# A change to a kernel

A Trainium2 kernel in Tile for eight cores. Each change is traced through the code before it is run; then its result is given, and at the end why.

## The inputs

From the reference program:

~~~python
D_MODEL = 2048
BATCH = 1
SEQ = 256
DEPTH = 1
CHUNK = 64
EPS = 1e-6
A_WIDTH = D_MODEL
A_GROUPS = 8
A_GROUP_W = A_WIDTH // A_GROUPS
A_BLOCK = 128
B_HEAD_DIM = 128
B_HEADS = D_MODEL // B_HEAD_DIM
KV_LATENT = D_MODEL // 4
IDX_HEADS = D_MODEL // 128
IDX_DIM = 64
TOPK_MAX = 256
Q_BLOCK = 128
D_FF = ((8 * D_MODEL + 3 * 256 - 1) // (3 * 256)) * 256
SPLIT_SIZES = (2 * A_WIDTH, B_HEADS * B_HEAD_DIM, KV_LATENT, IDX_HEADS * IDX_DIM, IDX_DIM, IDX_HEADS, 2 * D_MODEL)
N_IN = 2 * A_WIDTH + B_HEADS * B_HEAD_DIM + KV_LATENT + IDX_HEADS * IDX_DIM + IDX_DIM + IDX_HEADS + 2 * D_MODEL
kernel_name = "hybrid_gmlp_dsa_block"
_first_inputs = setup_float32
_narrow_inputs = setup_float32
~~~

## The kernel

This version passes the check below. Parts that the changes do not touch are left out, as marked.

~~~python
import numpy as np
import concourse.bass as bass
import concourse.tile as tile
from concourse import mybir
BF = mybir.dt.bfloat16
F32 = mybir.dt.float32
ACT = mybir.ActivationFunctionType
ALU = mybir.AluOpType
AX = mybir.AxisListType
PEE = mybir.EngineType.PE
PLE = mybir.EngineType.Pool
SPE = mybir.EngineType.SP
C8 = ("core_a", "core_b", "hbm")
NEG = -1.0e30
GONE = -3.0e38
G = [list(range(8))]
EPS = 1e-6
def input_shard_spec():
    return {
        "a_ln_g": (None, C8),
        "a_ln_b": (None, C8),
        "a_w_s": (None, C8, None, None),
# ... lines 23 to 49 left out
def kernel(tc, ins, outs):
# ... lines 51 to 53 left out
    t_d = nc.inline_tensor(t_np, name="tbl")
    id_d = nc.inline_tensor(np.eye(128).astype(ml_dtypes.bfloat16), name="idt")
    adm_d = nc.inline_tensor(adm_np, name="admt")
    with (
        tc.sbuf_pool(name="const", bufs=1) as cp,
        tc.sbuf_pool(name="wts", bufs=1) as wp,
        tc.sbuf_pool(name="acts", bufs=1) as ap,
        tc.sbuf_pool(name="tmp", bufs=2) as tp,
        tc.psum_pool(name="ps", bufs=1) as pp,
    ):
        ea = ap.tile([128, 2, 2048], BF, name="ea")
        eb = ap.tile([128, 2, 8, 256], BF, name="eb")
        ec = ap.tile([128, 2, 8, 256], BF, name="ec")
        ed = ap.tile([128, 2, 8, 256], BF, name="ed")
        qi = cp.tile([128, 8, 32], F32, name="qi")
        kT = cp.tile([128, 8, 32], F32, name="kT")
        cT = cp.tile([128, 8, 128], BF, name="cT")
        vsa = cp.tile([128, 8, 2, 2], F32, name="vsa")
        bias = cp.tile([128, 2, 256], BF, name="bias")
        hst = cp.tile([128, 8, 2], F32, name="hst")
        s_all = cp.tile([128, 2, 8], F32, name="s_all")
        css = cp.tile([128, 8, 1], F32, name="css")
        shared = [ea, eb, ec, ed, qi, kT, cT, vsa, bias, hst, s_all, css]
        with tc.collective(replica_groups=G, shared_outs=[t[:] for t in shared], sems=29) as cc:
            with tc.manual_schedule(engines={PEE, PLE, SPE, mybir.EngineType.DVE, mybir.EngineType.Activation}):
                _body(tc, nc, ins, outs[0], cc, cp, wp, ap, tp, pp, shared, t_d, id_d, adm_d)
def _body(tc, nc, ins, out, cc, cp, wp, ap, tp, pp, shared, t_d, id_d, adm_d):
    V, S, PE, GP, SY = nc.vector, nc.scalar, nc.tensor, nc.gpsimd, nc.sync
    ea, eb, ec, ed, qi, kT, cT, vsa, bias, hst, s_all, css = shared
    x = ins["x"]
    wv = ins["w_in"][0].rearrange("(k p) n -> p k n", p=128)
    SYNC = mybir.DependencyInfo(mybir.DependencyClass.Sync, mybir.DependencyReason.DATA)
    sems = list(cc.sems)
    def exch(dst, src, pat, kind="repeat", **kw):
        sem = sems.pop(0)
        kw[kind] = pat
        inc = cc.remote_dma_broadcast_einops(dst, src, remote_sem=sem, **kw)
        cc.wait_inc(sem, inc, acquire=[dst])
    def gather(dst, src):
        exch(dst, src, "R p t -> S p R t")
    paced = []
    gate_on = None
    SCALE = 128.0 ** -0.5
    def ld(out, in_):
        d = SY.dma_start(out=out, in_=in_)
        if len(paced) >= 4:
            tc.add_manual_dep(d.ins, paced[-4].ins.name, SYNC, reason="pace")
        elif gate_on is not None:
            tc.add_manual_dep(d.ins, gate_on.ins.name, SYNC, reason="behind the exchange")
        paced.append(d)
    w_g = wp.tile([128, 16, 704], BF, name="w_g")
    w_up = wp.tile([128, 16, 704], BF, name="w_up")
    xn = w_up[:].rearrange("p k n -> p (k n)")[:, 0:4096].rearrange("p (a d) -> p a d", a=2)
    xr = x[0].rearrange("(a p) d -> p a d", p=128)
    identb = cp.tile([128, 128], BF, name="identb")
    g1n = cp.tile([16, 128], BF, name="g1n")
    for c in range(4):
        SY.dma_start(out=xn[:, :, c * 512 : (c + 1) * 512], in_=xr[:, :, c * 512 : (c + 1) * 512])
        if c == 0:
            SY.dma_start(out=identb[:], in_=id_d[:, :])
            SY.dma_start(out=g1n[:], in_=ins["norm1_g"][0].rearrange("(k p) -> k p", p=128))
    zeros = w_g[:].rearrange("p k n -> p (k n)")[:, 0:512]
    V.memset(zeros, 0.0)
    tiny = cp.tile([128, 1], F32, name="tiny")
    V.memset(tiny[:], 0.0)
    S.activation(out=tiny[:], in_=tiny[:], func=ACT.Gelu_apprx_tanh)
    pid = SY.partition_id()
    vpid = V.partition_id()
    w_kw = wp.tile([128, 16, 80], BF, name="w_kw")
    w_qi = wp.tile([128, 16, 128], BF, name="w_qi", tag="t4", bufs=2)
    w_ck = wp.tile([128, 16, 128], BF, name="w_ck", tag="t4", bufs=2)
    def halves(t, src, n=4):
        w = max(t.shape[1] // n, 4)
        n = t.shape[1] // w
        for i in range(n):
            ld(t[:, i * w : (i + 1) * w, :], src[:, i * w : (i + 1) * w])
    def big(name):
        return wp.tile([128, 16, 256], BF, name=name, tag="wbig", bufs=5)
    def wbig(name, off):
        t = big(name)
        halves(t, wv[:, :, bass.ds(pid * 256 + off, 256)])
        return t
    def wsq(name, key):
        t = big(name)
        halves(t, ins[key][0].rearrange("(k p) n -> p k n", p=128))
        return t
    w_v = wbig("w_v", 2048)
    small = cp.tile([8, 128], BF, name="small")
    SY.dma_start(out=small[0:4, :], in_=ins["kv_norm_g"][0].rearrange("(a p) -> a p", p=128))
    SY.dma_start(out=small[4:6, :], in_=ins["norm2_g"][0].rearrange("(a p) -> a p", p=128))
    wsn = cp.tile([128, 128], BF, name="wsn")
    SY.dma_start(out=wsn[:], in_=ins["a_w_s"][0, 0])
    halves(w_qi, wv[:, :, bass.ds(pid * 128 + 6656, 128)])
    ld(w_kw[:], wv[:, :, slice(7680, 7760)])
    tbl = cp.tile([128, 224], F32, name="tbl_s")
    SY.dma_start(out=tbl[:], in_=t_d[:, :])
    w_q = wbig("w_q", 4096)
    identf = tbl[:, 0:128]
    esel = tbl[:, 128:160]
    hmask = tbl[:, 160:224].rearrange("p (r h) -> p r h", r=4)
    onesf = cp.tile([128, 128], F32, name="onesf")
    V.memset(onesf[:], 1.0)
    onesb = cp.tile([128, 1], BF, name="onesb")
    V.memset(onesb[:], 1.0)
    mhalf = cp.tile([128, 4], F32, name="mhalf")
    V.memset(mhalf[:], -0.5)
    def acc(shape, name):
        return pp.tile(shape, F32, name=name, tag="acc", bufs=4)
    def ptr(shape, name, dt=BF):
        return pp.tile(shape, dt, name=name, tag="tr", bufs=2)
    def psm(shape, name, dt=F32):
        return pp.tile(shape, dt, name=name, tag="sm", bufs=2)
    def t1k(shape, name, dt=F32):
        return tp.tile(shape, dt, name=name, tag="t1k", bufs=6)
    def rsqrt(dst, src, scale):
        n = src.shape[-1]
        t = tp.tile([src.shape[0], n], F32, name="rs_t")
        V.tensor_scalar(out=t[:], in0=src, scalar1=scale, scalar2=EPS, op0=ALU.mult, op1=ALU.add)
        GP.tensor_tensor(out=dst, in0=t[:], in1=mhalf[0 : src.shape[0], 0:n], op=ALU.pow)
    def bcast_d(nat, on_act=False):
        d = t1k([128, 2, 128], "bc_d")
        for a in range(2):
            if on_act:
                S.activation(out=d[:, a, :], in_=identf, func=ACT.Copy, scale=nat[:, a : a + 1])
            else:
                V.tensor_scalar(out=d[:, a, :], in0=identf, scalar1=nat[:, a : a + 1], scalar2=None, op0=ALU.mult)
        return d
    def bcast_mm(d, name, on_act=False):
        ps = psm([128, 2, 128], "bc_ps")
        PE.matmul(ps[:].rearrange("p a t -> p (a t)"), onesf[:], d[:].rearrange("p a t -> p (a t)"), start=True, stop=True)
        r = cp.tile([128, 2, 128], F32, name=name)
        (S.copy if on_act else V.tensor_copy)(out=r[:], in_=ps[:])
        return r
    pwarm = acc([128, 512], "pwarm")
    def warm(n):
        for _ in range(n):
            PE.matmul(pwarm[:], zeros[:, 0:128], zeros, start=True, stop=True)
# ... lines 191 to 193 left out
    g1f = cp.tile([128, 16], F32, name="g1f")
    V.tensor_copy(out=g1f[:], in_=pg1[:])
    xh = ap.tile([128, 16, 256], BF, name="xh")
    xl = eb[:].rearrange("p a r t -> p (a r) t")
    junk = tp.tile([128, 256], BF, name="junk", bufs=1)
    pq = acc([128, 256], "pq")
    pqv = pq[:].rearrange("p (s a t) -> p s a t", s=8, a=2)
    def qi_mm(src, k, start, stop):
        PE.matmul(pqv, w_qi[:, k, :], src[:, k, :].rearrange("p (a s t) -> p s a t", a=2, s=8), start=start, stop=stop)
    vg = cp.tile([128, 2, 256], F32, name="vg", tag="C2", bufs=1)
    vst = cp.tile([128, 2, 2], F32, name="vst")
    ss = cp.tile([128, 2], F32, name="ss")
    rsx = cp.tile([128, 2], F32, name="rsx")
    pts = []
    for c in range(4):
        pt = (ptr if c % 2 else psm)([128, 4, 256], "pt", BF)
        for k4 in range(4):
            for tt in range(2):
                k = c * 4 + k4
                PE.transpose(pt[:, k4, tt * 128 : (tt + 1) * 128], xn[:, tt, k * 128 : (k + 1) * 128], identb[:])
        if c < 3:
            for k in range(c * 4, c * 4 + 4):
                S.activation(out=xh[:, k, :], in_=pt[:, k % 4, :], func=ACT.Copy, scale=g1f[:, k : k + 1])
        pts.append(pt)
        warm(1)
    for tt in range(2):
        S.activation(out=ed[:, 0].rearrange("p r t -> p (r t)"), in_=xn[:, tt, :], func=ACT.Square, accum_out=ss[:, tt : tt + 1])
    def lo(k):
        V.scalar_tensor_tensor(out=xl[:, k, :], in0=pts[k // 4][:, k % 4, :], scalar=g1f[:, k : k + 1], in1=xh[:, k, :], op0=ALU.mult, op1=ALU.subtract)
    for k in range(4):
        lo(k)
    for k in range(12, 16):
        V.tensor_scalar(out=xh[:, k, :], in0=pts[3][:, k % 4, :], scalar1=g1f[:, k : k + 1], scalar2=None, op0=ALU.mult)
    for k in range(4, 16):
        lo(k)
        if k == 13:
            rsqrt(rsx[:], ss[:], 1.0 / 2048)
    xos = []
    for nm, src in (("xoh", xh[:]), ("xol", xl)):
        t = cp.tile([128, 16, 2, 16], BF, name=nm)
        V.tensor_copy(out=t[:], in_=src.rearrange("p k (a r t) -> p k a r t", a=2, r=8)[:, :, :, bass.ds(vpid, 1), :].rearrange("p k a r t -> p k a (r t)"))
        xos.append(t[:].rearrange("p k a t -> p k (a t)"))
    rxd = bcast_d(rsx)
    xck = ed[:, 1].rearrange("p r t -> p (r t)").rearrange("p (k t) -> p k t", k=16)
    xo = cp.tile([128, 2, 256], BF, name="xo")
    V.tensor_copy(out=xo[:], in_=xn[:, :, bass.ds(vpid * 256, 256)])
    V.tensor_copy(out=xck, in_=xh[:, :, bass.ds((vpid % 2) * 128, 128)])
    pvs = [acc([128, 256], "pv") for _ in range(2)]
    for k0 in (0, 8):
        for tt in range(2):
            for k in range(k0, k0 + 8):
                PE.matmul(pvs[tt][:], xh[:, k, tt * 128 : (tt + 1) * 128], w_v[:, k, :], start=(k == 0), stop=(k == 15))
    for tt in range(2):
        S.activation(out=vg[:, tt, :], in_=pvs[tt][:], func=ACT.Gelu_apprx_tanh, scale=rsx[:, tt : tt + 1], accum_out=vst[:, 0, tt : tt + 1])
    for k in range(16):
        qi_mm(xh, k, k == 0, False)
    for k in range(16):
        qi_mm(xl, k, False, k == 15)
    for tt in range(2):
        S.activation(out=ed[:, 0, 0, :], in_=vg[:, tt, :], func=ACT.Square, accum_out=vst[:, 1, tt : tt + 1])
    pk = psm([80, 32], "pk")
    for i, src in enumerate(xos):
        for k in range(16):
            PE.matmul(pk[:], w_kw[:, k, :], src[:, k, :], start=(i == 0 and k == 0), stop=(i == 1 and k == 15))
    rxb = bcast_mm(rxd, "rxb", on_act=True)
    qi_own = cp.tile([128, 8, 32], F32, name="qi_own")
    V.tensor_copy(out=qi_own[:].rearrange("p s t -> p (s t)"), in_=pq[:])
    exch(qi[:], qi_own[:], "R p S t -> S p R t", kind="rearrange")
    kT_own = cp.tile([128, 32], F32, name="kT_own")
    for i in range(2):
        k_copy = V.tensor_copy(out=kT_own[i * 64 : (i + 1) * 64, :], in_=pk[0:64, :])
    gather(kT[:], kT_own[:])
    k_sent = cc.last_trigger
    gather(vsa[:].rearrange("p r a s -> p r (a s)"), vst[:].rearrange("p a s -> p (a s)"))
    wix = cp.tile([16, 4, 32], F32, name="wix")
    V.tensor_copy(out=wix[:], in_=pk[64:80, :].unsqueeze(1).to_broadcast([16, 4, 32]))
    qT = cp.tile([128, 2, 256], BF, name="qT")
    pqq = acc([128, 2, 256], "pqq")
    def q_mm(n, ks):
        for k in ks:
            PE.matmul(pqq[:, n, :], w_q[:, k, n * 128 : (n + 1) * 128], xh[:, k, :], start=(k == 0), stop=(k == 15))
    q_mm(0, range(16))
    rxf = rxb[:].rearrange("p a t -> p (a t)")
    nsr = cp.tile([128, 2], F32, name="nsr")
    V.tensor_scalar(out=nsr[:], in0=rsx[:], scalar1=-SCALE, scalar2=None, op0=ALU.mult)
    psr = cp.tile([128, 2], F32, name="psr")
    V.tensor_scalar(out=psr[:], in0=rsx[:], scalar1=SCALE, scalar2=None, op0=ALU.mult)
    rxc = cp.tile([128, 128], F32, name="rxc")
    V.tensor_copy(out=rxc[:], in_=rxf[:, bass.ds((vpid % 2) * 128, 128)])
    ckv_ = wv[:, :, bass.ds((pid // 2) * 128 + 6144, 128)]
    ld(w_ck[:, 0:8, :], ckv_[:, 0:8])
    gate_on = k_copy
    paced.clear()
    ld(w_ck[:, 8:16, :], ckv_[:, 8:16])
    adm = cp.tile([32, 256], F32, name="adm_s")
    SY.dma_start(out=adm[:], in_=adm_d[bass.ds(pid, 1), :, :].rearrange("a p k -> (a p) k"))
    lng = cp.tile([128, 256], BF, name="lng")
    SY.dma_start(out=lng[:], in_=ins["a_ln_g"][0:1, :].to_broadcast([128, 256]))
    lnb = cp.tile([128, 256], BF, name="lnb")
    SY.dma_start(out=lnb[:], in_=ins["a_ln_b"][0:1, :].to_broadcast([128, 256]))
    bs = cp.tile([128, 128], BF, name="bs")
    SY.dma_start(out=bs[:], in_=ins["a_b_s"][0, 0:1, :].to_broadcast([128, 128]))
    gt = [cp.tile([128, 2, 256], BF, name=f"g{nm}") for nm in "ab"]
    pgt = [None, None]
    def gate_mm(i, n, ks=range(16)):
        if n == 0 and ks[0] == 0:
            pgt[i] = acc([128, 2, 256], "pg")
        w = (w_ga, w_gb)[i]
        for k in ks:
            PE.matmul(pgt[i][:, n, :], w[:, k, n * 128 : (n + 1) * 128], xh[:, k, :], start=(k == 0), stop=(k == 15))
    def gate_act(i):
        gs = tp.tile([128, 2, 256], F32, name="gu")
        V.tensor_tensor(out=gs[:], in0=pgt[i][:], in1=rxf.unsqueeze(1).to_broadcast([128, 2, 256]), op=ALU.mult)
        th = tp.tile([128, 2, 256], BF, name="th", bufs=1)
        S.activation(out=th[:], in_=gs[:], func=ACT.Tanh, scale=0.5)
        V.tensor_scalar(out=gt[i][:], in0=th[:], scalar1=0.5, scalar2=0.5, op0=ALU.mult, op1=ALU.add)
    psm_w = psm([128, 16], "psm_w")
    PE.matmul(psm_w[:], wix[:].rearrange("p r t -> p (r t)"), identf[0:16, 0:16], start=True, stop=True)
    wm = cp.tile([128, 4, 16], F32, name="wm")
    V.tensor_tensor(out=wm[:], in0=hmask, in1=psm_w[:].unsqueeze(1).to_broadcast([128, 4, 16]), op=ALU.mult)
    wrt = cp.tile([128, 4], F32, name="wrt")
    V.tensor_reduce(out=wrt[:], in_=wm[:], axis=AX.X, op=ALU.add)
# ... lines 316 to 319 left out
    wsT = cp.tile([128, 128], BF, name="wsT")
    S.copy(out=wsT[:], in_=pws[:])
    GP.memset(wsT[64:128, 0:64], 0.0)
    kvg = cp.tile([128, 6], F32, name="kvg")
    S.copy(out=kvg[:], in_=psml[:, 0:6])
    kTs = cp.tile([128, 2, 8, 16], F32, name="kTs")
# ... lines 326 to 332 left out
    for hh2 in range(2):
        for half in range(2):
# ... lines 335 to 338 left out
            rn = tp.tile([128, 256], F32, name="rl", bufs=2)
            if rl is None:
                V.tensor_scalar(out=rn[:], in0=pl[:], scalar1=0.0, scalar2=wrt[:, rt : rt + 1], op0=ALU.max, op1=ALU.mult)
            else:
                re_ = t1k([128, 256], "re_")
                S.activation(out=re_[:], in_=pl[:], func=ACT.Relu)
                V.scalar_tensor_tensor(out=rn[:], in0=re_[:], scalar=wrt[:, rt : rt + 1], in1=rl[:], op0=ALU.mult, op1=ALU.add)
            rl = rn
    pc = acc([128, 128], "pc")
    for k in range(16):
        PE.matmul(pc[:], w_ck[:, k, :], xck[:, k, :], start=(k == 0), stop=(k == 15))
    w_u = wbig("w_u", 0)
    w_uk = wp.tile([128, 4, 2, 128], BF, name="w_uk")
    ld(w_uk[:], ins["w_uk"][0].rearrange("(k p) h d -> p k h d", p=128))
    w_uv = wp.tile([128, 4, 256], BF, name="w_uv")
    ld(w_uv[:], ins["w_uv"][0].rearrange("(k p) h d -> p k (h d)", p=128))
    w_ga = wbig("w_ga", 7760)
    w_gb = wbig("w_gb", 9808)
    w_oa = wsq("w_oa_s", "w_oa")
    q_mm(1, range(10))
    psc = psm([32, 256], "psc")
    PE.matmul(psc[:], esel, rl[:], start=True, stop=True)
    q_mm(1, range(10, 16))
    c_own = cp.tile([128, 128], BF, name="c_own")
    V.tensor_tensor(out=c_own[:], in0=pc[:], in1=rxc[:], op=ALU.mult)
    gather(cT[:], c_own[:])
    c_sq = cp.tile([128, 128], BF, name="c_sq")
    S.activation(out=c_sq[:], in_=c_own[:], func=ACT.Square)
    S.copy(out=qT[:], in_=pqq[:])
    sc = cp.tile([32, 256], F32, name="sc")
    V.tensor_tensor(out=sc[:], in0=psc[:], in1=adm[:], op=ALU.add)
    def topk(n):
        nonlocal sc, tk
        for _ in range(n):
            m8 = tp.tile([32, 8], F32, name="m8")
            tk = V.max(out=m8[:], in_=sc[:])
            sn = tp.tile([32, 256], F32, name="sn")
            V.match_replace(out=sn[:], in_to_replace=m8[:], in_values=sc[:], imm_value=GONE)
            sc = sn
# ... lines 378 to 380 left out
    for n in range(2):
        for k in range(16):
            PE.matmul(pu[:, n, :], w_u[:, k, n * 128 : (n + 1) * 128], xh[:, k, :], start=(k == 0), stop=(k == 15))
            if n == 0 and k == 7:
                pcs = psm([128, 1], "pcs")
                PE.matmul(pcs[:], c_sq[:], onesb[:], start=True, stop=True)
                css_own = cp.tile([128, 1], F32, name="css_own")
                S.copy(out=css_own[:], in_=pcs[:])
                gather(css[:], css_own[:])
    vs4 = cp.tile([128, 4], F32, name="vs4")
    V.tensor_reduce(out=vs4[:], in_=vsa[:].rearrange("p r a s -> p (a s) r"), axis=AX.X, op=ALU.add)
    mv = cp.tile([128, 4], F32, name="mv")
    GP.tensor_scalar(out=mv[:], in0=vs4[:], scalar1=1.0 / 2048, scalar2=None, op0=ALU.mult)
    msq = cp.tile([128, 2], F32, name="msq")
    GP.tensor_tensor(out=msq[:], in0=mv[:, 0:2], in1=mv[:, 0:2], op=ALU.mult)
    var = cp.tile([128, 2], F32, name="var")
    GP.tensor_tensor(out=var[:], in0=mv[:, 2:4], in1=msq[:], op=ALU.subtract)
    vare = cp.tile([128, 2], F32, name="vare")
    GP.tensor_scalar(out=vare[:], in0=var[:], scalar1=0.0, scalar2=EPS, op0=ALU.max, op1=ALU.add)
    rsv = cp.tile([128, 2], F32, name="rsv")
    GP.tensor_tensor(out=rsv[:], in0=vare[:], in1=mhalf[:, 0:2], op=ALU.pow)
    mr = cp.tile([128, 2], F32, name="mr")
    GP.tensor_tensor(out=mr[:], in0=mv[:, 0:2], in1=rsv[:], op=ALU.mult)
    nmv = cp.tile([128, 2], F32, name="nmv")
    GP.tensor_scalar(out=nmv[:], in0=mr[:], scalar1=-1.0, scalar2=None, op0=ALU.mult)
# ... lines 406 to 408 left out
        S.activation(out=cg[:, k, :], in_=cTf[:, k, :], func=ACT.Copy, scale=kvg[:, k : k + 1])
    vn = cp.tile([128, 2, 256], BF, name="vn")
    v1s = []
    for tt in range(2):
        v1 = t1k([128, 256], "v1", BF)
        S.activation(out=v1[:], in_=vg[:, tt, :], func=ACT.Identity, scale=rsv[:, tt : tt + 1], bias=nmv[:, tt : tt + 1])
# ... lines 415 to 424 left out
    csum = cp.tile([128, 2], F32, name="csum")
    V.tensor_reduce(out=csum[:], in_=css[:].rearrange("p (k a) s -> p a (k s)", a=2), axis=AX.X, op=ALU.add)
    rsc = cp.tile([128, 2], F32, name="rsc")
    rsqrt(rsc[:], csum[:], 1.0 / 512)
    for tt in range(2):
        v2 = t1k([128, 256], "v2", BF)
        GP.tensor_tensor(out=v2[:], in0=v1s[tt][:], in1=lng[:], op=ALU.mult)
        GP.tensor_tensor(out=vn[:, tt, :], in0=v2[:], in1=lnb[:], op=ALU.add)
    rcd = bcast_d(rsc, on_act=True)
    rcb = bcast_mm(rcd, "rcb", on_act=True)
    vh = cp.tile([128, 2, 256], BF, name="vh")
    uT = cp.tile([128, 2, 256], F32, name="uT", tag="D2", bufs=1)
    us = tp.tile([128, 2, 256], F32, name="gu")
    topk(2)
    V.tensor_tensor(out=us[:], in0=pu[:], in1=rxf.unsqueeze(1).to_broadcast([128, 2, 256]), op=ALU.mult)
    S.activation(out=uT[:], in_=us[:], func=ACT.Gelu_apprx_tanh)
    S.activation(out=tiny[:], in_=tiny[:], func=ACT.Exp)
    for a in range(2):
        S.activation(out=vh[:, a, :], in_=pvh[:, a, :], func=ACT.Copy, scale=rsc[:, a : a + 1])
    gate_mm(0, 0)
    topk(2)
    w_gu = wp.tile([128, 16, 128], BF, name="w_gu", tag="t4", bufs=2)
    b0 = cp.tile([32, 256], F32, name="b0")
    gate_on = V.tensor_scalar(out=b0[:], in0=sc[:], scalar1=-2.0e38, scalar2=NEG, op0=ALU.is_gt, op1=ALU.mult)
    paced.clear()
    w_ob = wsq("w_ob_s", "w_ob")
    w_out = wsq("w_out_s", "w_out")
    gv = ins["w_ff_gate"][0].rearrange("(k p) n -> p k n", p=128)
    uv_ = ins["w_ff_up"][0].rearrange("(k p) n -> p k n", p=128)
    halves(w_g[:, 0:12, 0:256], gv[:, 0:12, 0:256])
    b_own = cp.tile([32, 256], BF, name="b_own")
    V.tensor_tensor(out=b_own[:], in0=b0[:], in1=adm[:], op=ALU.add)
    exch(bias[:], b_own[:], "R (a t) s -> S (R t) a s", sizes={"a": 2})
    khT = cp.tile([128, 2, 256], BF, name="khT")
    V.tensor_tensor(out=khT[:], in0=pkh[:], in1=rcb[:].rearrange("p a t -> p (a t)").unsqueeze(1).to_broadcast([128, 2, 256]), op=ALU.mult)
    psv = ptr([128, 2, 2, 128], "psv", F32)
    for n in range(2):
        for tt in range(2):
            PE.matmul(psv[:, n, tt, :], vn[:, tt, n * 128 : (n + 1) * 128], wsT[:], start=True, stop=True)
    ya_own = cp.tile([128, 512], BF, name="ya_own")
    sv = cp.tile([128, 4, 128], F32, name="sv", tag="B2", bufs=1)
    V.tensor_tensor(out=sv[:], in0=psv[:].rearrange("p n a t -> p (n a) t"), in1=bs[:].unsqueeze(1).to_broadcast([128, 4, 128]), op=ALU.add)
    V.tensor_tensor(out=ya_own[:], in0=sv[:].rearrange("p a t -> p (a t)"), in1=uT[:].rearrange("p a t -> p (a t)"), op=ALU.mult)
# ... lines 468 to 470 left out
    for tt in range(2):
# ... lines 472 to 477 left out
    for tt in range(2):
        nk = 128 * (tt + 1)
        pat = pats[tt]
        mx = tp.tile([128, 2], F32, name="mx")
        V.reduce_max(out=mx[:], in_=pat[:, :, 0:nk], axis=AX.X)
        nm = tp.tile([128, 2], F32, name="nm")
        V.tensor_scalar(out=nm[:], in0=mx[:], scalar1=nsr[:, tt : tt + 1], scalar2=None, op0=ALU.mult)
        sm = tp.tile([128, 2], F32, name="sm_")
# ... lines 486 to 490 left out
    for tt in range(2):
        nk = 128 * (tt + 1)
        ri = tp.tile([128, 2], F32, name="ri")
        V.reciprocal(out=ri[:], in_=sms[tt][:])
        for h in range(2):
            pb = tp.tile([128, 256], BF, name="pb", bufs=4)
            V.tensor_scalar(out=pb[:, 0:nk], in0=pes[tt][:, h, 0:nk], scalar1=ri[:, h : h + 1], scalar2=None, op0=ALU.mult)
            pbs.append(pb)
    def p_transpose(tt):
        pT = ptr([128, 2, 2, 128], "pT")
        for h in range(2):
            for a in range(tt + 1):
                PE.transpose(pT[:, h, a, :], pbs[tt * 2 + h][:, a * 128 : (a + 1) * 128], identb[:])
        pTs = tp.tile([128, 2, 2, 128], BF, name="pTs")
        V.tensor_copy(out=pTs[:, :, 0 : tt + 1, :], in_=pT[:, :, 0 : tt + 1, :])
        return pTs
    def attend(tt, pTs):
        py = psm([128, 2, 128], "py")
        for h in range(2):
            for a in range(tt + 1):
                PE.matmul(py[:, h, :], vh[:, a, h * 128 : (h + 1) * 128], pTs[:, h, a, :], start=(a == 0), stop=(a == tt))
        yb_own = tp.tile([128, 2, 128], BF, name="yb_own")
        S.copy(out=yb_own[:], in_=py[:])
        gather(eb[:, tt], yb_own[:].rearrange("p n t -> p (n t)"))
# ... lines 515 to 527 left out
        for tt in range(2):
            PE.transpose(pxo[:, n, tt * 128 : (tt + 1) * 128], xo[:, tt, n * 128 : (n + 1) * 128], identb[:])
    xoT = cp.tile([128, 2, 256], BF, name="xoT")
    V.tensor_copy(out=xoT[:], in_=pxo[:])
# ... lines 532 to 535 left out
    av = cp.tile([128, 2, 256], F32, name="av", tag="C2", bufs=1)
    xg = cp.tile([128, 2, 256], F32, name="xg", tag="B2", bufs=1)
    for o in range(2):
        V.tensor_scalar(out=xg[:, o, :], in0=xoT[:, o, :], scalar1=kvg[:, 4 + o : 5 + o], scalar2=None, op0=ALU.mult)
    hT = cp.tile([128, 2, 256], F32, name="hT", tag="D2", bufs=1)
    hnat = cp.tile([128, 2, 256], F32, name="hnat")
    hst_own = cp.tile([128, 2], F32, name="hst_own")
    def square_mm(name, w, rhs):
        p = acc([128, 2, 128], name)
        for o in range(2):
            for k in range(16):
                mm = PE.matmul(p[:, o, :], w[:, k, o * 128 : (o + 1) * 128], rhs(k // 2, k % 2), start=(k == 0), stop=(k == 15))
        return p, mm
    def mix(tt):
        ts = slice(tt * 128, (tt + 1) * 128)
        pa, _ = square_mm("pa", w_oa, lambda r, n: yav[:, r, n, tt, :])
        V.tensor_tensor(out=av[:, :, ts], in0=pa[:], in1=gt[0][:, :, ts], op=ALU.mult)
        pb_, _ = square_mm("pb_", w_ob, lambda r, n: yv[:, tt, r, n, :])
        bm = t1k([128, 2, 128], "bm")
        near = V.tensor_tensor(out=bm[:], in0=pb_[:], in1=gt[1][:, :, ts], op=ALU.mult)
        m_own = tp.tile([128, 2, 128], BF, name="m_own")
        V.tensor_tensor(out=m_own[:], in0=bm[:], in1=av[:, :, ts], op=ALU.add)
        gather(ec[:, tt], m_own[:].rearrange("p n t -> p (n t)"))
        return near
    def project(tt):
        ts = slice(tt * 128, (tt + 1) * 128)
        ph, _ = square_mm("ph", w_out, lambda r, n: mv_[:, tt, r, n, :])
        hg_own = tp.tile([128, 2, 128], BF, name="hg_own")
        for o in range(2):
            near = V.scalar_tensor_tensor(out=hg_own[:, o, :], in0=ph[:, o, :], scalar=kvg[:, 4 + o : 5 + o], in1=xg[:, o, ts], op0=ALU.mult, op1=ALU.add)
        gather(ed[:, tt], hg_own[:].rearrange("p n t -> p (n t)"))
        V.tensor_tensor(out=hT[:, :, ts], in0=ph[:], in1=xoT[:, :, ts], op=ALU.add)
        return near
    def h_rows(tt):
        phn = psm([128, 256], "phn")
        for n in range(2):
            tr = PE.transpose(phn[:, n * 128 : (n + 1) * 128], hT[:, n, tt * 128 : (tt + 1) * 128], identf)
        S.activation(out=junk[:], in_=phn[:], func=ACT.Square, accum_out=hst_own[:, tt : tt + 1])
        V.tensor_copy(out=hnat[:, tt, :], in_=phn[:])
        return tr
    def u01(i):
        ld(w_up[:, i * 4 : i * 4 + 4, 0:256], uv_[:, i * 4 : i * 4 + 4, 0:256])
    gate_on = mix(0)
    paced.clear()
    ld(w_g[:, 12:16, 0:256], gv[:, 12:16, 0:256])
    u01(0)
    u01(1)
    mix(1)
    gate_on = project(0)
    paced.clear()
    u01(2)
    u01(3)
    gate_on = project(1)
# ... lines 589 to 591 left out
    fbuf = [ea[:, 0], ea[:, 1], eb[:, 0], eb[:, 1], ec[:, 0], ec[:, 1]]
    fbuf = [f.rearrange("p (r t) -> p r t", r=8) if i < 2 else f for i, f in enumerate(fbuf)]
    sgs = {}
    def ffn_mm(ps, w, cs, tts=None):
        for tt in (None,) if tts is None else tts:
            for k in range(16):
                rhs = hv[:, :, k // 2, k % 2, :] if tt is None else hv[:, tt, k // 2, k % 2, :]
                dst = ps.rearrange("p (a t) -> p a t", a=2)
                PE.matmul(dst if tt is None else dst[:, tt, :], w[:, k, cs], rhs, start=(k == 0), stop=(k == 15))
    def gate_silu(j, ps):
        gs = t1k([128, 256], "gs")
        V.tensor_tensor(out=gs[:], in0=ps, in1=rhf, op=ALU.mult)
        sg = tp.tile([128, 256], F32, name="sg", bufs=4)
        S.activation(out=sg[:], in_=gs[:], func=ACT.Silu)
        V.tensor_tensor(out=sg[:], in0=sg[:], in1=rhf, op=ALU.mult)
        sgs[j] = sg
    def up_mul(j, ps):
        f_own = tp.tile([128, 256], BF, name="f_own")
        V.tensor_tensor(out=f_own[:], in0=ps, in1=sgs[j][:], op=ALU.mult)
        gather(fbuf[j], f_own[:])
    def cols(j):
        return slice(j * 128, (j + 1) * 128)
    first = [(acc([128, 256], f"p{nm}{j}"), w, j) for nm, w in (("g", w_g), ("u", w_up)) for j in range(2)]
    for p, w, j in first[0:2]:
        ffn_mm(p[:], w, cols(j), (0,))
    gate_on = h_rows(1)
    S.activation(out=tiny[:], in_=tiny[:], func=ACT.Silu)
    gather(hst[:], hst_own[:])
    paced.clear()
    halves(w_g[:, 4:16, 256:704], gv[:, 4:16, 256:704])
    halves(w_up[:, :, 256:704], uv_[:, :, 256:704])
    wdn = ins["w_ff_down"][0].rearrange("(r f) n -> r f n", r=8)
    w_d = []
    for j in range(5):
        if j % 2 == 0:
            w_dt = wp.tile([128, 2, 8, 256], BF, name=f"w_d{j}", tag="wbig", bufs=5)
        w_d.append(w_dt[:, j % 2])
        ld(w_d[j], wdn[:, j * 128 : (j + 1) * 128, :].rearrange("r p n -> p r n"))
    w_dr = w_dt[:, 1, 0:4]
    for r in range(8):
        SY.dma_start(out=w_dt[r * 16 : (r + 1) * 16, 1, 0:4, :], in_=wdn[r, 640:704, :].rearrange("(c p) n -> p c n", p=16))
    fg = cp.tile([128, 256], BF, name="fg")
    SY.dma_start(out=fg[:], in_=ins["final_g"][:].unsqueeze(0).to_broadcast([128, 256]))
    hss = cp.tile([128, 2], F32, name="hss")
    V.tensor_reduce(out=hss[:], in_=hst[:].rearrange("p r a -> p a r"), axis=AX.X, op=ALU.add)
    rsh = cp.tile([128, 2], F32, name="rsh")
    rsqrt(rsh[:], hss[:], 1.0 / 2048)
    rhd = bcast_d(rsh)
    for p, w, j in first[2:4]:
        ffn_mm(p[:], w, cols(j), (0,))
    for p, w, j in first[0:3]:
        ffn_mm(p[:], w, cols(j), (1,))
    rhf = bcast_mm(rhd, "rhb")[:].rearrange("p a t -> p (a t)")
    for p, w, j in first[0:2]:
        gate_silu(j, p[:])
# ... lines 647 to 649 left out
    for j in range(2, 5):
        p = acc([128, 256], "pg")
        ffn_mm(p[:], w_g, cols(j))
        gate_silu(j, p[:])
    for i, w in enumerate((w_g, w_up)):
        V.tensor_copy(out=w_gu[:, :, i * 64 : (i + 1) * 64], in_=w[:, :, 640:704])
    for j in range(2, 5):
        p = acc([128, 256], "pu")
        ffn_mm(p[:], w_up, cols(j))
        up_mul(j, p[:])
    p = acc([128, 256], "pgu")
    ffn_mm(p[:], w_gu, slice(0, 128))
    f_own = tp.tile([128, 256], BF, name="f_own")
    gu = tp.tile([128, 2, 256], F32, name="gu")
    sg = tp.tile([128, 256], F32, name="sg", bufs=4)
    V.tensor_tensor(out=gu[0:64, 0, :], in0=p[0:64, :], in1=rhf[0:64, :], op=ALU.mult)
    S.activation(out=sg[0:64, :], in_=gu[0:64, 0, :], func=ACT.Silu)
    V.tensor_tensor(out=gu[0:64, 1, :], in0=p[64:128, :], in1=rhf[64:128, :], op=ALU.mult)
    V.tensor_tensor(out=f_own[0:64, :], in0=sg[0:64, :], in1=gu[0:64, 1, :], op=ALU.mult)
    f5 = fbuf[5][:, 0:4, :]
    exch(f5, f_own[0:64, :], "R (c p) t -> S (R p) c t", sizes={"c": 4})
    pds = [acc([128, 256], f"pd{tt}") for tt in range(2)]
    for js in (range(4), range(4, 6)):
        for tt in range(2):
            for j in js:
                for r in range(8 if j < 5 else 4):
                    PE.matmul(pds[tt][:], fbuf[j][:, r, tt * 128 : (tt + 1) * 128], w_d[j][:, r, :] if j < 5 else w_dr[:, r, :], start=(j == 0 and r == 0), stop=(j == 5 and r == 3))
    def tail(tt):
        h2 = t1k([128, 256], "h2")
        V.tensor_tensor(out=h2[:], in0=pds[tt][:], in1=hnat[:, tt, :], op=ALU.add)
        s_own = tp.tile([128, 1], F32, name="s_own")
        S.activation(out=junk[:], in_=h2[:], func=ACT.Square, accum_out=s_own[:])
        o_own = tp.tile([128, 256], BF, name="o_own")
        V.tensor_tensor(out=o_own[:], in0=h2[:], in1=fg[:], op=ALU.mult)
        gather(s_all[:, tt, :].unsqueeze(2), s_own[:])
        gather(ed[:, tt], o_own[:])
    def scale(tt):
        so = tp.tile([128, 1], F32, name="so")
        V.tensor_reduce(out=so[:], in_=s_all[:, tt, :], axis=AX.X, op=ALU.add)
        rf = tp.tile([128, 1], F32, name="rf")
        rsqrt(rf[:], so[:], 1.0 / 2048)
        return rf
    def store(tt, rf):
        res = xh[:].rearrange("p (a k) t -> p a (k t)", a=2)[:, tt, :]
        for c in range(2):
            cs = slice(c * 1024, (c + 1) * 1024)
            o_ = ed[:, tt].rearrange("p r t -> p (r t)")[:, cs]
            if c == 0:
                S.activation(out=res[:, cs], in_=o_, func=ACT.Copy, scale=rf[:])
            else:
                V.tensor_scalar(out=res[:, cs], in0=o_, scalar1=rf[:], scalar2=None, op0=ALU.mult)
            (S, SY)[c].dma_start(out=out[0, tt * 128 : (tt + 1) * 128, cs], in_=res[:, cs])
    tail(0)
    rf0 = scale(0)
    tail(1)
    store(0, rf0)
    rf1 = scale(1)
    store(1, rf1)
~~~

## The check

Each version is built for the chip and then run in the instruction-level simulator with its race detector on. The run must end, and the outputs must be finite and agree with the reference within bounds. A version can fail by a data race, a semaphore race, a deadlock, NaN or inf, wrong values, a read of memory that it has not written, or a refusal by the build. The simulator fills memory that was never written with NaN and refuses most reads of bytes that still belong to an earlier tile. Tile gives a tile its slot at its first write; tiles of one tag take their slots in the order in which the code first writes them, while other ready work may be reordered; a deadlock over slots is found when the kernel is built.

## Change 1, to the kernel above

~~~diff
--- before.py
+++ after.py
@@ -70,16 +70,18 @@
         cT = cp.tile([128, 8, 128], BF, name="cT")
         vsa = cp.tile([128, 8, 2, 2], F32, name="vsa")
         bias = cp.tile([128, 2, 256], BF, name="bias")
-        hst = cp.tile([128, 8, 2], F32, name="hst")
-        s_all = cp.tile([128, 2, 8], F32, name="s_all")
+        s_all9 = cp.tile([128, 9, 3], F32, name="s_all")
+        hst9 = cp.tile([128, 9, 2], F32, name="hst")
+        s_all, hst = s_all9[:, 0:8], hst9[:, 0:8]
         css = cp.tile([128, 8, 1], F32, name="css")
-        shared = [ea, eb, ec, ed, qi, kT, cT, vsa, bias, hst, s_all, css]
-        with tc.collective(replica_groups=G, shared_outs=[t[:] for t in shared], sems=29) as cc:
+        pk_all = cp.tile([80, 8, 32], F32, name="pk_all")
+        shared = [ea, eb, ec, ed, qi, kT, cT, vsa, bias, hst, s_all, css, pk_all]
+        with tc.collective(replica_groups=G, shared_outs=[t[:] for t in shared], sems=32) as cc:
             with tc.manual_schedule(engines={PEE, PLE, SPE, mybir.EngineType.DVE, mybir.EngineType.Activation}):
-                _body(tc, nc, ins, outs[0], cc, cp, wp, ap, tp, pp, shared, t_d, id_d, adm_d)
-def _body(tc, nc, ins, out, cc, cp, wp, ap, tp, pp, shared, t_d, id_d, adm_d):
+                _body(tc, nc, ins, outs[0], cc, cp, wp, ap, tp, pp, shared, s_all9, hst9, t_d, id_d, adm_d)
+def _body(tc, nc, ins, out, cc, cp, wp, ap, tp, pp, shared, s_all9, hst9, t_d, id_d, adm_d):
     V, S, PE, GP, SY = nc.vector, nc.scalar, nc.tensor, nc.gpsimd, nc.sync
-    ea, eb, ec, ed, qi, kT, cT, vsa, bias, hst, s_all, css = shared
+    ea, eb, ec, ed, qi, kT, cT, vsa, bias, hst, s_all, css, pk_all = shared
     x = ins["x"]
     wv = ins["w_in"][0].rearrange("(k p) n -> p k n", p=128)
     SYNC = mybir.DependencyInfo(mybir.DependencyClass.Sync, mybir.DependencyReason.DATA)
@@ -107,11 +109,13 @@
     xr = x[0].rearrange("(a p) d -> p a d", p=128)
     identb = cp.tile([128, 128], BF, name="identb")
     g1n = cp.tile([16, 128], BF, name="g1n")
-    for c in range(4):
+    w_v = wp.tile([128, 16, 256], BF, name="w_v", tag="wbig", bufs=5)
+    def x_chunk(c):
         SY.dma_start(out=xn[:, :, c * 512 : (c + 1) * 512], in_=xr[:, :, c * 512 : (c + 1) * 512])
-        if c == 0:
-            SY.dma_start(out=identb[:], in_=id_d[:, :])
-            SY.dma_start(out=g1n[:], in_=ins["norm1_g"][0].rearrange("(k p) -> k p", p=128))
+    x_chunk(0)
+    SY.dma_start(out=identb[:], in_=id_d[:, :])
+    SY.dma_start(out=g1n[:], in_=ins["norm1_g"][0].rearrange("(k p) -> k p", p=128))
+    x_chunk(1)
     zeros = w_g[:].rearrange("p k n -> p (k n)")[:, 0:512]
     V.memset(zeros, 0.0)
     tiny = cp.tile([128, 1], F32, name="tiny")
@@ -119,7 +123,7 @@
     S.activation(out=tiny[:], in_=tiny[:], func=ACT.Gelu_apprx_tanh)
     pid = SY.partition_id()
     vpid = V.partition_id()
-    w_kw = wp.tile([128, 16, 80], BF, name="w_kw")
+    w_kw = wp.tile([128, 2, 80], BF, name="w_kw")
     w_qi = wp.tile([128, 16, 128], BF, name="w_qi", tag="t4", bufs=2)
     w_ck = wp.tile([128, 16, 128], BF, name="w_ck", tag="t4", bufs=2)
     def halves(t, src, n=4):
@@ -137,14 +141,17 @@
         t = big(name)
         halves(t, ins[key][0].rearrange("(k p) n -> p k n", p=128))
         return t
-    w_v = wbig("w_v", 2048)
+    for c in range(4):
+        ld(w_v[:, c * 4 : c * 4 + 4, :], wv[:, c * 4 : c * 4 + 4, bass.ds(pid * 256 + 2048, 256)])
+        if c < 2:
+            x_chunk(c + 2)
+    ld(w_kw[:], wv[:, bass.ds(pid * 2, 2), slice(7680, 7760)])
     small = cp.tile([8, 128], BF, name="small")
     SY.dma_start(out=small[0:4, :], in_=ins["kv_norm_g"][0].rearrange("(a p) -> a p", p=128))
     SY.dma_start(out=small[4:6, :], in_=ins["norm2_g"][0].rearrange("(a p) -> a p", p=128))
     wsn = cp.tile([128, 128], BF, name="wsn")
     SY.dma_start(out=wsn[:], in_=ins["a_w_s"][0, 0])
     halves(w_qi, wv[:, :, bass.ds(pid * 128 + 6656, 128)])
-    ld(w_kw[:], wv[:, :, slice(7680, 7760)])
     tbl = cp.tile([128, 224], F32, name="tbl_s")
     SY.dma_start(out=tbl[:], in_=t_d[:, :])
     w_q = wbig("w_q", 4096)
@@ -165,6 +172,8 @@
         return pp.tile(shape, dt, name=name, tag="sm", bufs=2)
     def t1k(shape, name, dt=F32):
         return tp.tile(shape, dt, name=name, tag="t1k", bufs=6)
+    def rsqrt_mean(dst, src):
+        GP.tensor_tensor(out=dst, in0=src, in1=mhalf[:, 0 : src.shape[-1]], op=ALU.pow)
     def rsqrt(dst, src, scale):
         n = src.shape[-1]
         t = tp.tile([src.shape[0], n], F32, name="rs_t")
@@ -205,74 +214,74 @@
     ss = cp.tile([128, 2], F32, name="ss")
     rsx = cp.tile([128, 2], F32, name="rsx")
     pts = []
+    pvs = [acc([128, 256], "pv") for _ in range(2)]
+    def lo(k):
+        V.scalar_tensor_tensor(out=xl[:, k, :], in0=pts[k // 4][:, k % 4, :], scalar=g1f[:, k : k + 1], in1=xh[:, k, :], op0=ALU.mult, op1=ALU.subtract)
+    def v_mm(c):
+        for tt in range(2):
+            for k in range(c * 4, c * 4 + 4):
+                PE.matmul(pvs[tt][:], xh[:, k, tt * 128 : (tt + 1) * 128], w_v[:, k, :], start=(k == 0), stop=(k == 15))
     for c in range(4):
         pt = (ptr if c % 2 else psm)([128, 4, 256], "pt", BF)
         for k4 in range(4):
             for tt in range(2):
                 k = c * 4 + k4
                 PE.transpose(pt[:, k4, tt * 128 : (tt + 1) * 128], xn[:, tt, k * 128 : (k + 1) * 128], identb[:])
-        if c < 3:
-            for k in range(c * 4, c * 4 + 4):
-                S.activation(out=xh[:, k, :], in_=pt[:, k % 4, :], func=ACT.Copy, scale=g1f[:, k : k + 1])
         pts.append(pt)
+        for k in range(c * 4, min(c * 4 + 4, 14)):
+            S.activation(out=xh[:, k, :], in_=pt[:, k % 4, :], func=ACT.Copy, scale=g1f[:, k : k + 1])
+        for k in range(max(c * 4, 14), c * 4 + 4):
+            V.tensor_scalar(out=xh[:, k, :], in0=pt[:, k % 4, :], scalar1=g1f[:, k : k + 1], scalar2=None, op0=ALU.mult)
+        for k in range(c * 4, c * 4 + 4):
+            lo(k)
         warm(1)
+        if c:
+            v_mm(c - 1)
+    v_mm(3)
     for tt in range(2):
         S.activation(out=ed[:, 0].rearrange("p r t -> p (r t)"), in_=xn[:, tt, :], func=ACT.Square, accum_out=ss[:, tt : tt + 1])
-    def lo(k):
-        V.scalar_tensor_tensor(out=xl[:, k, :], in0=pts[k // 4][:, k % 4, :], scalar=g1f[:, k : k + 1], in1=xh[:, k, :], op0=ALU.mult, op1=ALU.subtract)
-    for k in range(4):
-        lo(k)
-    for k in range(12, 16):
-        V.tensor_scalar(out=xh[:, k, :], in0=pts[3][:, k % 4, :], scalar1=g1f[:, k : k + 1], scalar2=None, op0=ALU.mult)
-    for k in range(4, 16):
-        lo(k)
-        if k == 13:
-            rsqrt(rsx[:], ss[:], 1.0 / 2048)
-    xos = []
-    for nm, src in (("xoh", xh[:]), ("xol", xl)):
-        t = cp.tile([128, 16, 2, 16], BF, name=nm)
-        V.tensor_copy(out=t[:], in_=src.rearrange("p k (a r t) -> p k a r t", a=2, r=8)[:, :, :, bass.ds(vpid, 1), :].rearrange("p k a r t -> p k a (r t)"))
-        xos.append(t[:].rearrange("p k a t -> p k (a t)"))
-    rxd = bcast_d(rsx)
+    xc = tp.tile([128, 2, 2, 256], BF, name="xc", tag="gu")
+    V.tensor_copy(out=xc[:, 0], in_=xh[:, bass.ds(vpid * 2, 2), :])
+    V.tensor_copy(out=xc[:, 1], in_=xl[:, bass.ds(vpid * 2, 2), :])
     xck = ed[:, 1].rearrange("p r t -> p (r t)").rearrange("p (k t) -> p k t", k=16)
+    V.tensor_copy(out=xck, in_=xh[:, :, bass.ds((vpid % 2) * 128, 128)])
     xo = cp.tile([128, 2, 256], BF, name="xo")
     V.tensor_copy(out=xo[:], in_=xn[:, :, bass.ds(vpid * 256, 256)])
-    V.tensor_copy(out=xck, in_=xh[:, :, bass.ds((vpid % 2) * 128, 128)])
-    pvs = [acc([128, 256], "pv") for _ in range(2)]
-    for k0 in (0, 8):
-        for tt in range(2):
-            for k in range(k0, k0 + 8):
-                PE.matmul(pvs[tt][:], xh[:, k, tt * 128 : (tt + 1) * 128], w_v[:, k, :], start=(k == 0), stop=(k == 15))
-    for tt in range(2):
-        S.activation(out=vg[:, tt, :], in_=pvs[tt][:], func=ACT.Gelu_apprx_tanh, scale=rsx[:, tt : tt + 1], accum_out=vst[:, 0, tt : tt + 1])
+    pk = psm([80, 256], "pk")
     for k in range(16):
         qi_mm(xh, k, k == 0, False)
+    for i in range(2):
+        for k in range(2):
+            PE.matmul(pk[:], w_kw[:, k, :], xc[:, i, k, :], start=(i == 0 and k == 0), stop=(i == 1 and k == 1))
+    pk_own = t1k([80, 8, 2, 16], "pk_own")
+    V.tensor_copy(out=pk_own[:], in_=pk[:].rearrange("p (a s t) -> p s a t", a=2, s=8))
+    exch(pk_all[:], pk_own[:].rearrange("p s a t -> p s (a t)"), "R p S t -> S p R t", kind="rearrange")
+    rsqrt(rsx[:], ss[:], 1.0 / 2048)
+    rxd = bcast_d(rsx)
     for k in range(16):
         qi_mm(xl, k, False, k == 15)
     for tt in range(2):
+        S.activation(out=vg[:, tt, :], in_=pvs[tt][:], func=ACT.Gelu_apprx_tanh, scale=rsx[:, tt : tt + 1], accum_out=vst[:, 0, tt : tt + 1])
+    for tt in range(2):
         S.activation(out=ed[:, 0, 0, :], in_=vg[:, tt, :], func=ACT.Square, accum_out=vst[:, 1, tt : tt + 1])
-    pk = psm([80, 32], "pk")
-    for i, src in enumerate(xos):
-        for k in range(16):
-            PE.matmul(pk[:], w_kw[:, k, :], src[:, k, :], start=(i == 0 and k == 0), stop=(i == 1 and k == 15))
-    rxb = bcast_mm(rxd, "rxb", on_act=True)
-    qi_own = cp.tile([128, 8, 32], F32, name="qi_own")
+    qi_own = t1k([128, 8, 32], "qi_own")
     V.tensor_copy(out=qi_own[:].rearrange("p s t -> p (s t)"), in_=pq[:])
     exch(qi[:], qi_own[:], "R p S t -> S p R t", kind="rearrange")
     kT_own = cp.tile([128, 32], F32, name="kT_own")
-    for i in range(2):
-        k_copy = V.tensor_copy(out=kT_own[i * 64 : (i + 1) * 64, :], in_=pk[0:64, :])
+    V.tensor_reduce(out=kT_own[0:64, :], in_=pk_all[0:64].rearrange("p r t -> p t r"), axis=AX.X, op=ALU.add)
+    k_copy = V.tensor_copy(out=kT_own[64:128, :], in_=kT_own[0:64, :])
     gather(kT[:], kT_own[:])
-    k_sent = cc.last_trigger
     gather(vsa[:].rearrange("p r a s -> p r (a s)"), vst[:].rearrange("p a s -> p (a s)"))
     wix = cp.tile([16, 4, 32], F32, name="wix")
-    V.tensor_copy(out=wix[:], in_=pk[64:80, :].unsqueeze(1).to_broadcast([16, 4, 32]))
+    V.tensor_reduce(out=wix[:, 0, :], in_=pk_all[64:80].rearrange("p r t -> p t r"), axis=AX.X, op=ALU.add)
+    V.tensor_copy(out=wix[:, 1:4, :], in_=wix[:, 0:1, :].to_broadcast([16, 3, 32]))
     qT = cp.tile([128, 2, 256], BF, name="qT")
     pqq = acc([128, 2, 256], "pqq")
     def q_mm(n, ks):
         for k in ks:
             PE.matmul(pqq[:, n, :], w_q[:, k, n * 128 : (n + 1) * 128], xh[:, k, :], start=(k == 0), stop=(k == 15))
     q_mm(0, range(16))
+    rxb = bcast_mm(rxd, "rxb", on_act=True)
     rxf = rxb[:].rearrange("p a t -> p (a t)")
     nsr = cp.tile([128, 2], F32, name="nsr")
     V.tensor_scalar(out=nsr[:], in0=rsx[:], scalar1=-SCALE, scalar2=None, op0=ALU.mult)
@@ -354,7 +363,9 @@
     ld(w_uv[:], ins["w_uv"][0].rearrange("(k p) h d -> p k (h d)", p=128))
     w_ga = wbig("w_ga", 7760)
     w_gb = wbig("w_gb", 9808)
-    w_oa = wsq("w_oa_s", "w_oa")
+    w_oa = big("w_oa_s")
+    oav = ins["w_oa"][0].rearrange("(k p) n -> p k n", p=128)
+    ld(w_oa[:, 0:4, :], oav[:, 0:4])
     q_mm(1, range(10))
     psc = psm([32, 256], "psc")
     PE.matmul(psc[:], esel, rl[:], start=True, stop=True)
@@ -447,6 +458,7 @@
     b0 = cp.tile([32, 256], F32, name="b0")
     gate_on = V.tensor_scalar(out=b0[:], in0=sc[:], scalar1=-2.0e38, scalar2=NEG, op0=ALU.is_gt, op1=ALU.mult)
     paced.clear()
+    halves(w_oa[:, 4:16, :], oav[:, 4:16])
     w_ob = wsq("w_ob_s", "w_ob")
     w_out = wsq("w_out_s", "w_out")
     gv = ins["w_ff_gate"][0].rearrange("(k p) n -> p k n", p=128)
@@ -570,7 +582,7 @@
         phn = psm([128, 256], "phn")
         for n in range(2):
             tr = PE.transpose(phn[:, n * 128 : (n + 1) * 128], hT[:, n, tt * 128 : (tt + 1) * 128], identf)
-        S.activation(out=junk[:], in_=phn[:], func=ACT.Square, accum_out=hst_own[:, tt : tt + 1])
+        S.activation(out=junk[:], in_=phn[:], func=ACT.Square, scale=2048**-0.5, accum_out=hst_own[:, tt : tt + 1])
         V.tensor_copy(out=hnat[:, tt, :], in_=phn[:])
         return tr
     def u01(i):
@@ -605,9 +617,10 @@
         S.activation(out=sg[:], in_=gs[:], func=ACT.Silu)
         V.tensor_tensor(out=sg[:], in0=sg[:], in1=rhf, op=ALU.mult)
         sgs[j] = sg
+    fo = [None]
     def up_mul(j, ps):
-        f_own = tp.tile([128, 256], BF, name="f_own")
-        V.tensor_tensor(out=f_own[:], in0=ps, in1=sgs[j][:], op=ALU.mult)
+        f_own = tp.tile([128, 256], BF, name="f_own", bufs=4)
+        fo[0] = V.tensor_tensor(out=f_own[:], in0=ps, in1=sgs[j][:], op=ALU.mult)
         gather(fbuf[j], f_own[:])
     def cols(j):
         return slice(j * 128, (j + 1) * 128)
@@ -626,16 +639,12 @@
         if j % 2 == 0:
             w_dt = wp.tile([128, 2, 8, 256], BF, name=f"w_d{j}", tag="wbig", bufs=5)
         w_d.append(w_dt[:, j % 2])
-        ld(w_d[j], wdn[:, j * 128 : (j + 1) * 128, :].rearrange("r p n -> p r n"))
-    w_dr = w_dt[:, 1, 0:4]
-    for r in range(8):
-        SY.dma_start(out=w_dt[r * 16 : (r + 1) * 16, 1, 0:4, :], in_=wdn[r, 640:704, :].rearrange("(c p) n -> p c n", p=16))
-    fg = cp.tile([128, 256], BF, name="fg")
-    SY.dma_start(out=fg[:], in_=ins["final_g"][:].unsqueeze(0).to_broadcast([128, 256]))
+        if j < 4:
+            ld(w_d[j], wdn[:, j * 128 : (j + 1) * 128, :].rearrange("r p n -> p r n"))
     hss = cp.tile([128, 2], F32, name="hss")
-    V.tensor_reduce(out=hss[:], in_=hst[:].rearrange("p r a -> p a r"), axis=AX.X, op=ALU.add)
+    V.tensor_reduce(out=hss[:], in_=hst9[:].rearrange("p r a -> p a r"), axis=AX.X, op=ALU.add)
     rsh = cp.tile([128, 2], F32, name="rsh")
-    rsqrt(rsh[:], hss[:], 1.0 / 2048)
+    rsqrt_mean(rsh[:], hss[:])
     rhd = bcast_d(rsh)
     for p, w, j in first[2:4]:
         ffn_mm(p[:], w, cols(j), (0,))
@@ -657,9 +666,18 @@
         p = acc([128, 256], "pu")
         ffn_mm(p[:], w_up, cols(j))
         up_mul(j, p[:])
+        if j == 3:
+            gate_on = fo[0]
+            paced.clear()
+            halves(w_d[4], wdn[:, 512:640, :].rearrange("r p n -> p r n"))
+            w_dr = w_dt[:, 1, 0:4]
+            for r in range(8):
+                SY.dma_start(out=w_dt[r * 16 : (r + 1) * 16, 1, 0:4, :], in_=wdn[r, 640:704, :].rearrange("(c p) n -> p c n", p=16))
+            fg = cp.tile([128, 256], BF, name="fg")
+            SY.dma_start(out=fg[:], in_=ins["final_g"][:].unsqueeze(0).to_broadcast([128, 256]))
     p = acc([128, 256], "pgu")
     ffn_mm(p[:], w_gu, slice(0, 128))
-    f_own = tp.tile([128, 256], BF, name="f_own")
+    f_own = tp.tile([128, 256], BF, name="f_own", bufs=4)
     gu = tp.tile([128, 2, 256], F32, name="gu")
     sg = tp.tile([128, 256], F32, name="sg", bufs=4)
     V.tensor_tensor(out=gu[0:64, 0, :], in0=p[0:64, :], in1=rhf[0:64, :], op=ALU.mult)
@@ -668,40 +686,51 @@
     V.tensor_tensor(out=f_own[0:64, :], in0=sg[0:64, :], in1=gu[0:64, 1, :], op=ALU.mult)
     f5 = fbuf[5][:, 0:4, :]
     exch(f5, f_own[0:64, :], "R (c p) t -> S (R p) c t", sizes={"c": 4})
-    pds = [acc([128, 256], f"pd{tt}") for tt in range(2)]
-    for js in (range(4), range(4, 6)):
-        for tt in range(2):
-            for j in js:
-                for r in range(8 if j < 5 else 4):
-                    PE.matmul(pds[tt][:], fbuf[j][:, r, tt * 128 : (tt + 1) * 128], w_d[j][:, r, :] if j < 5 else w_dr[:, r, :], start=(j == 0 and r == 0), stop=(j == 5 and r == 3))
-    def tail(tt):
+    pd0 = acc([128, 256], "pd0")
+    pd1 = [acc([128, 128], f"pd1{h}") for h in range(2)]
+    def down(dst, tt, cs, js):
+        for j in js:
+            for r in range(8 if j < 5 else 4):
+                PE.matmul(dst, fbuf[j][:, r, tt * 128 : (tt + 1) * 128], w_d[j][:, r, cs] if j < 5 else w_dr[:, r, cs], start=(j == 0 and r == 0), stop=(j == 5 and r == 3))
+    halves_ = [slice(0, 128), slice(128, 256)]
+    down(pd0[:], 0, slice(0, 256), range(4))
+    for h in range(2):
+        down(pd1[h][:], 1, halves_[h], range(4))
+    down(pd0[:], 0, slice(0, 256), range(4, 6))
+    for h in range(2):
+        down(pd1[h][:], 1, halves_[h], range(4, 6))
+    s_own = cp.tile([128, 3], F32, name="s_own")
+    def tail(i, ps, tt, cs):
+        n = cs.stop - cs.start
         h2 = t1k([128, 256], "h2")
-        V.tensor_tensor(out=h2[:], in0=pds[tt][:], in1=hnat[:, tt, :], op=ALU.add)
-        s_own = tp.tile([128, 1], F32, name="s_own")
-        S.activation(out=junk[:], in_=h2[:], func=ACT.Square, accum_out=s_own[:])
+        V.tensor_tensor(out=h2[:, 0:n], in0=ps, in1=hnat[:, tt, cs], op=ALU.add)
+        S.activation(out=junk[:, 0:n], in_=h2[:, 0:n], func=ACT.Square, scale=2048**-0.5, accum_out=s_own[:, i : i + 1])
         o_own = tp.tile([128, 256], BF, name="o_own")
-        V.tensor_tensor(out=o_own[:], in0=h2[:], in1=fg[:], op=ALU.mult)
-        gather(s_all[:, tt, :].unsqueeze(2), s_own[:])
-        gather(ed[:, tt], o_own[:])
-    def scale(tt):
+        V.tensor_tensor(out=o_own[:, 0:n], in0=h2[:, 0:n], in1=fg[:, cs], op=ALU.mult)
+        if i == 0:
+            gather(s_all[:, :, 0:1], s_own[:, 0:1])
+        elif i == 2:
+            gather(s_all[:, :, 1:3], s_own[:, 1:3])
+        gather(ed[:, tt, :, cs], o_own[:, 0:n])
+    def scale(i, n):
         so = tp.tile([128, 1], F32, name="so")
-        V.tensor_reduce(out=so[:], in_=s_all[:, tt, :], axis=AX.X, op=ALU.add)
+        V.tensor_reduce(out=so[:], in_=s_all9[:, :, i : i + n], axis=AX.XY, op=ALU.add)
         rf = tp.tile([128, 1], F32, name="rf")
-        rsqrt(rf[:], so[:], 1.0 / 2048)
+        rsqrt_mean(rf[:], so[:])
         return rf
     def store(tt, rf):
         res = xh[:].rearrange("p (a k) t -> p a (k t)", a=2)[:, tt, :]
-        for c in range(2):
-            cs = slice(c * 1024, (c + 1) * 1024)
-            o_ = ed[:, tt].rearrange("p r t -> p (r t)")[:, cs]
+        for c, (a, b) in enumerate(((0, 640), (640, 2048))):
+            o_ = ed[:, tt].rearrange("p r t -> p (r t)")[:, a:b]
             if c == 0:
-                S.activation(out=res[:, cs], in_=o_, func=ACT.Copy, scale=rf[:])
+                S.activation(out=res[:, a:b], in_=o_, func=ACT.Copy, scale=rf[:])
             else:
-                V.tensor_scalar(out=res[:, cs], in0=o_, scalar1=rf[:], scalar2=None, op0=ALU.mult)
-            (S, SY)[c].dma_start(out=out[0, tt * 128 : (tt + 1) * 128, cs], in_=res[:, cs])
-    tail(0)
-    rf0 = scale(0)
-    tail(1)
+                V.tensor_scalar(out=res[:, a:b], in0=o_, scalar1=rf[:], scalar2=None, op0=ALU.mult)
+            (S, SY)[c].dma_start(out=out[0, tt * 128 : (tt + 1) * 128, a:b], in_=res[:, a:b])
+    tail(0, pd0[:], 0, slice(0, 256))
+    tail(1, pd1[0][:], 1, halves_[0])
+    rf0 = scale(0, 1)
+    tail(2, pd1[1][:], 1, halves_[1])
     store(0, rf0)
-    rf1 = scale(1)
+    rf1 = scale(1, 2)
     store(1, rf1)
~~~

### Trace

1. The diff in order, facts only.
 - Allocation: `s_all9` [128,9,3] and `hst9` [128,9,2] replace `s_all` and `hst`, which become views of rows 0:8. `pk_all` [80,8,32] is new and shared. Sems go from 29 to 32.
 - Loads: `w_v` (tag `wbig`) is interleaved with `x_chunk`. `w_kw` shrinks to [128,2,80].
 - `rsqrt_mean`: a GP `pow` with no scale and no EPS.
 - Front: `pvs` are declared earlier and `v_mm` runs per chunk. `xos` is replaced by `xc` (tag `gu`), and `pk` becomes [80,256], exchanged as partial sums.
 - `w_oa` is loaded in two parts.
 - `h_rows`: the Square gets `scale=2048**-0.5`.
 - FFN: `f_own` has 4 bufs. `w_d[4]`, `w_dr` and `fg` load later.
 - `hss` reduces `hst9`, and `rsh` uses `rsqrt_mean`.
 - Tail: `pd0` and two `pd1`, one `s_own` [128,3], three tails, and `scale` reducing `s_all9` over XY. The store splits at column 640.

2. Semaphores. `exch` pops one sem per call. Added calls: one for `pk_all`. The old tail made 2 × 2 = 4 gathers; the new one makes two of `s_all` and three of `ed`, so 5. Growth is 2 and the supply grew by 3. Each semaphore is popped once and its wait names its own `dst`, so no increment of one exchange meets another's wait.

3. Accumulator slots. Tag `acc` has 4: `pwarm`, `pq`, `pv`, `pv`. First writes in the new code: `pwarm`, then the two `pv` in `v_mm(0)` at c=1, then `pq` in `qi_mm`. All four fit before `pqq`, the fifth, which was also fifth before. Do interleaved groups clear one another's bits? `pk` (tag `sm`), `pq` and each `pv` are separate tiles, and PSUM tiles are padded to a bank, so a `start` clears only its own bank. That closes it.

4. The `sm` slots. `pt` uses `psm` at c=0 and c=2 and `ptr` at c=1 and c=3. `pk` follows and needs the c=0 slot, whose last readers are `lo(0..3)` inside trip c=0, ahead of `pk` on their queues. `bc_ps` comes after `pk`; it reuses the c=2 slot, read last by `lo(8..11)`. No cycle appears. `lo` needs `pts[k // 4]`, and `pts.append(pt)` precedes the call.

5. Split of `xh`. c=0..2: `min(c*4+4, 14)` gives 4, 8, 12, so ScalarE does all of them, and `range(max(c*4,14), c*4+4)` is empty. c=3: ScalarE does 12 and 13, VectorE does 14 and 15. All 16 are written before `v_mm(3)` and the later copies.

6. Partial key sums. Core p contracts k = 2p and 2p+1: `w_kw` loads `bass.ds(pid * 2, 2)` and `xc` copies `bass.ds(vpid * 2, 2)`, the same rows. `xc` is 2×2×256×2 = 2048 bytes, the same as `gu` (2×256×4). `pk` holds four matmuls: start at i=0,k=0, stop at i=1,k=1. `pk_own` is [80,8,2,16], viewed as [80,8,32]. The destination `pk_all` is [80, R, 32], and the reduce over `p t r` sums the 8 sources. Partitions 64:80 go to `wix` 0:16, a single-input VectorE operand at a legal start. Rows 64:128 of `kT_own` are copied from 0:64. All of `kT_own` is written before its gather.

7. Removed name. `k_sent` is gone. Its printed uses are only its assignment; lines 316 to 332 are partly left out, so a hidden use cannot be judged.

8. Weights. `w_oa[:, 0:4]` is loaded first and 4:16 later by `halves`: shape 12, w = max(3,4) = 4, n = 3. Full cover. `w_d[4]` = `w_dt[:, 0]` has 8 rows: w = 4, n = 2. `w_dr` fills rows 0:4 of half 1 on all 128 partitions through eight 16-partition DMAs. `w_d[4]` is read only in `down(..., range(4, 6))`. `fg` is read in `tail`, after its load in program order.

9. Down projection. `pd0` plus two `pd1` are three `acc` tiles of four. Each group starts at j=0,r=0 and stops at j=5,r=3. Columns 0:128 and 128:256 of `w_d` match `halves_`. In `tail`, i=0 writes `s_own[:,0]`, i=1 column 1, i=2 column 2, and the second gather sends columns 1:3 after both.

10. Ninth row of `hst9`. Reader: `V.tensor_reduce(out=hss[:], in_=hst9[:].rearrange("p r a -> p a r"), ...)` takes r = 0..8. Writer: `gather(hst[:], hst_own[:])`, where `hst` is `hst9[:, 0:8]`, so rows 0..7. Who writes `hst9[:, 8]`? The name is passed to `_body` and appears after that only in this reduce. The name does not exist in the old code, so the left-out unchanged lines cannot name it either. Can a hunk be missing? Offsets run +2, +4, +7, +9, +11, +12, +13, +9, +18 and agree with the next hunk headers, so no added line is hidden. The intended content is evidently EPS, since `rsqrt_mean` adds none.

11. Could row 8 hold something finite? `hst9` is in `cp` with bufs=1 under its own name, so no earlier tile wrote there. The memory was never written, and the simulator fills such memory with NaN. The reduce reads 9 values per output, so `hss` is NaN on all 128 partitions and on every schedule. `rsh` is then NaN, as are `rhd` and `rhf`, and `gate_silu` and `gate_act`-style products after it.

12. `s_all9` has the same gap. Writers: `gather(s_all[:, :, 0:1], ...)` and `gather(s_all[:, :, 1:3], ...)` on rows 0..7. Reader: `s_all9[:, :, i : i + n]` over 9 rows. Row 8 is never written, so `rf` is NaN too and scales every stored output.

13. Weighing. Slots, semaphores, shapes and partial sums held up in the printed lines. The unwritten ninth rows are certain on every core and schedule; the first to be met is the `hss` reduce, well before the tail. Nothing in Tile objects to it visibly, since the tile itself is written in rows 0..7. The likely report is therefore a NaN arising at `hss` rather than a refused read, though a report phrased as an unwritten read is the near alternative. Forecast: non-finite values on the way, from `hst9[:, 8]`.

Verdict before the run: it produces NaN or inf (chance of passing: 3 in 100).

### Result

The version read memory that it had not written, or went out of bounds.

~~~text
concourse.bass_interp.WorkerFailure: Worker process crashed during simulation: 1 (exit code 1), 2 (exit code 1)
Worker 1 raised RuntimeError: Attempt to read data for sbuf tensor hst_119 (id: 16) accessed memory that's partially uninitialized
(The other workers' errors are in this exception's `raised`, and on stderr.)
~~~

## Why change 1 failed

Another version passed the same check. Against the failing version:

~~~diff
--- before.py
+++ after.py
@@ -118,6 +118,9 @@
     x_chunk(1)
     zeros = w_g[:].rearrange("p k n -> p (k n)")[:, 0:512]
     V.memset(zeros, 0.0)
+    V.memset(hst9[:, 8, :], EPS)
+    V.memset(s_all9[:, 8, :], EPS)
+    V.memset(s_all9[:, 8, 2:3], 0.0)
     tiny = cp.tile([128, 1], F32, name="tiny")
     V.memset(tiny[:], 0.0)
     S.activation(out=tiny[:], in_=tiny[:], func=ACT.Gelu_apprx_tanh)
~~~

`hst9` has nine rows, but the only writer printed is `gather(hst[:], hst_own[:])`, and `hst` is `hst9[:, 0:8]`. Then `V.tensor_reduce(out=hss[:], in_=hst9[:].rearrange("p r a -> p a r"), ...)` reads nine rows. The gather's wait orders rows 0 to 7 only; no order could help row 8, because no instruction writes it. Eight of nine rows are written, hence "partially uninitialized" for tensor `hst_119`. The message names the tensor, not the instruction; this reduce is the only read of all nine rows printed.

The rule comes from the message: a VectorE read of an sbuf tensor that covers bytes never written is refused before any value is computed.

`s_all9` has the same gap, read in `scale` after `hss` in program order. The repair cures both with real data: row 8 of each tile gets `EPS`, and column 2 of that row in `s_all9` is then set to 0.0, so `scale(0, 1)` adds EPS once and `scale(1, 2)` adds EPS plus 0. This is the epsilon that `rsqrt_mean` no longer adds. The passing kernel before the change used tiles with one entry for each of the eight cores, and `rsqrt` with `EPS`.

A chip would be harmed too, by the code: whatever bytes lie in row 8 enter every sum and both norms. Not run on a chip.

The trace in hindsight. The cause was right, but the form of the failure was called wrongly. Steps 10 and 11 decided it: `hst9[:, 8]` has no writer and the reduce takes r = 0..8.

Step 13 is false in "The likely report is therefore a NaN arising at `hss` rather than a refused read": the read itself was refused. Step 11 is false in "`hss` is NaN on all 128 partitions and on every schedule": the run stopped at the read, so `hss` was never computed in the simulator. Its next sentence, on `rsh`, `rhd` and `rhf`, falls with it; besides, `gate_act` multiplies by `rxf`, not by `rhf`.

Step 12's second gap is real, and the passing version fills it. Step 12 is false in "so `rf` is NaN too and scales every stored output": the run stopped at the read of `hst9`, so `scale` never computed `rf`. The recounted semaphores (growth 2, supply 3), bytes (2048) and splits agree with the code. Step 7 rested on left-out lines; the passing version keeps that removal.

To carry over. When a tile gains a spare row for a constant such as epsilon and a reduction is widened to include it, look for the instruction that writes that row. In this simulator an unwritten row makes that reduction's read itself fail, before any NaN can spread.
